# A change to a kernel

A Trainium2 kernel in raw Bass. Each change is traced through the code before it is run; then its result is given, and at the end why.

## The inputs

From the reference program:

~~~python
D_MODEL = 1024
BATCH = 1
SEQ = 256
DEPTH = 1
N_META = 16
S5_WIDTH = D_MODEL // 2
S5_GROUP = 16
S5_GROUPS = S5_WIDTH // S5_GROUP
S5_STATE = 64
DT_MIN = 1e-3
DT_MAX = 1e-1
M_HEADS = 4
M_DK = D_MODEL // 8
M_DV = D_MODEL // 4
M_QK_WIDTH = M_HEADS * M_DK
M_V_WIDTH = M_HEADS * M_DV
M_CHUNK = 64
CONV_WIDTH = 4
D_FF = 4 * D_MODEL
ALPHA = (2.0 * DEPTH) ** 0.25
BETA = (8.0 * DEPTH) ** -0.25
LN_EPS = 1e-5
IN_SIZES = (S5_WIDTH, M_QK_WIDTH, M_QK_WIDTH, M_V_WIDTH, M_V_WIDTH, M_HEADS, M_HEADS, D_MODEL, D_MODEL)
IN_WIDTH = sum(IN_SIZES)
F_GATE_OFFSET = S5_WIDTH + 2 * M_QK_WIDTH + 2 * M_V_WIDTH + M_HEADS
MIX_WIDTH = D_MODEL
HEAD_DIM = 64
ATTN_WIDTH = MIX_WIDTH // 2
N_Q_HEADS = ATTN_WIDTH // HEAD_DIM
N_KV_HEADS = 2
KV_WIDTH = N_KV_HEADS * HEAD_DIM
TOK_WIDTH = MIX_WIDTH - ATTN_WIDTH
N_TOK_HEADS = TOK_WIDTH // HEAD_DIM
N_IN = ATTN_WIDTH + 2 * KV_WIDTH + 2 * TOK_WIDTH
CHUNK = 128
Q_BLOCK = 128
GRID_W = 64
ROPE_THETA = 10000.0
D_FF_2 = 2816
def setup_inputs(seed=0):
    out = dict(first_inputs(seed))
    for name, value in second_inputs(seed + 1).items():
        if name != "x":
            out[name + "_2"] = value
    return out
def setup_inputs(seed=0):
    import zlib
    import numpy as np
    out = dict(_drawn_inputs(seed))
    spreads = {}
    factors = {'qk_conv_b': 8.0,
     's5_lambda_re': 64.0,
     's5_lambda_im': 59.976,
     's5_log_dt': 61.296,
     's5_b_re': 64.0,
     's5_b_im': 64.0,
     's5_c_re': 64.0,
     's5_c_im': 64.0,
     'm_norm_g': 7.538,
     'b_up': 4.402,
     'b_ada_2': 3.815,
     'g_norm1_2': 3.943,
     'g_q_2': 8.0,
     'g_k_2': 8.0,
     'g_tok_v_2': 7.664,
     'b_s_2': 64.0,
     'g_attn_out_2': 5.027,
     'g_tok_out_2': 5.008,
     'g_norm2_2': 3.797,
     'b_conv_2': 8.0}
    for name, (base, spread) in spreads.items():
        noise = np.random.default_rng([zlib.crc32(name.encode()), seed]).standard_normal(out[name].shape)
        drawn = base * np.exp(spread * noise) if base else spread * noise
        out[name] = __import__('jax').numpy.asarray(drawn.astype(out[name].dtype))
    for name, factor in factors.items():
        out[name] = (out[name] * factor).astype(out[name].dtype)
    return out
~~~

## The kernel

This version passes the check below. Parts that the changes do not touch are left out, as marked.

~~~python
from contextlib import ExitStack
import concourse.bass as bass
from concourse import mybir
F32 = mybir.dt.float32
F32R = mybir.dt.float32r
ACT = mybir.ActivationFunctionType
ALU = mybir.AluOpType
AX = mybir.AxisListType
P = 128
D = 1024
KD = D // P
SEQ = 256
META = 16
TOK = SEQ + META
NT = SEQ // P
S5W, S5G, S5H, S5P = 512, 32, 16, 64
NS5 = S5G * S5P // P
CH = S5W // P
STEP = 4
NCK = TOK // STEP
MCK = META // STEP
HEADS, DK, DV = 4, 128, 256
# ... lines 23 to 31 left out
LN_EPS = 1e-5
# ... lines 33 to 58 left out
COLS = {}
# ... lines 60 to 71 left out
NGATE = 32 + HEADS
C_ID, C_ONE, C_BLK, C_ROT, C_SWAP, C_MASK, C_T = 0, 128, 256, 384, 512, 640, 768
C_ONE_ = C_T + NCK
NCONST = C_ONE_ + 1
# ... lines 76 to 84 left out
SCORES_AT = (27, 31, 35, 38)
# ... lines 86 to 89 left out
class Steps:
    def __init__(self, eng, sem):
        self.eng, self.sem, self.n, self.at = eng, sem, 0, None
    def __call__(self, ins):
        ins.then_inc(self.sem, 1)
# ... lines 95 to 101 left out
def two_blocks(nc: bass.Bass, A: dict, out: bass.AP):
    with ExitStack() as ctx:
# ... lines 104 to 112 left out
        res = sb("res", [P, KD, TOK])
        cols = sb("cols", [P, NCOL])
        cst = sb("cst", [P, NCONST])
# ... lines 116 to 135 left out
        zre, zim = (b[:, :, :].rearrange("p s (i h) -> p s i h", i=STEP) for b in (btr, bti))
# ... lines 137 to 147 left out
        rest_of_tab = sb("rest_of_tab", [P, NS5 * 2 * TOK - 2 * 4 * SEQ - 3 * KD * SEQ])
        ph1 = ExitStack()
        tg_s = sb("tg_s", [P, KD, SEQ], F32, ph1)
        tg_oc = sb("tg_oc", [P, NS5 * (STEP + 1) * 2 * S5H], F32, ph1)
        tg_o = tg_oc[:, 0:KD * SEQ].rearrange("p (k t) -> p k t", k=KD)
        cpr = tg_oc[:, :].rearrange("p (s b h) -> p s b h", s=NS5, b=STEP + 1)
        vtk = sb("vtk", [P, 3, HEADS, DV + 1], F32, ph1)
        qkT = sb("qkT", [P, 8, TOK + 3], F32, ph1)
        uT = sb("uT", [P, CH, STEP, NCK], F32, ph1)
        hraw = sb("hraw", [P, NT, HEADS, DV + 1], F32, ph1)
        swork = sb("swork", [P, 4, TOK], F32, ph1)
        sA, sB = swork[:, 0:2, :], swork[:, 2:4, :]
        zz = sb("zz", [P, 2, TOK], F32, ph1)
        xst = sb("xst", [P, 2, 4, SEQ // STEP], F32, ph1)
        cv = sb("cv", [P, 2, TOK], F32, ph1)
        vr = sb("vr", [P, 2, TOK], F32, ph1)
        eepp = sb("eepp", [P, 1280], F32, ph1)
        ee, pp = eepp[:, 0:640], eepp[:, 640:1280]
        s5m = eepp[:, 0:1024].rearrange("p (n s h) -> p n s h", n=4, s=NS5)
        y4 = btr[:, :, 0:SEQ // STEP]
        rows = sb("rows", [HEADS, 4, TOK], F32, ph1)
        wg = xst[:, :, :, :].rearrange("p a q j -> p (a q j)")[:, 0:KD * NGATE].rearrange("p (k g) -> p k g", k=KD)
        bg = sb("bg", [HEADS, 2], F32, ph1)
        sel = sb("sel", [HEADS, HEADS, P], F32, ph1)
        aT = sb("aT", [P, 3, HEADS], F32, ph1)
        floor = sb("floor", [P, NT, HEADS], F32, ph1)
        hst = sb("hst", [P, 6], F32, ph1)
        hmv = sb("hmv", [P, NT, HEADS, 2], F32, ph1)
        hsm = sb("hsm", [P, 4, NT, HEADS], F32, ph1)
        early = hraw[:, :, :, :].rearrange("p t h e -> p (t h e)")
        toep = early[:, 0:2048].rearrange("p (s r) -> p s r", s=NS5)
        cpi = sb("cpi", [P, NS5, STEP + 1, 2 * S5H], F32, ph1)
        sv = sb("sv", [P, 52, NS5], F32, ph1)
        skip = sb("skip", [2 * S5H, NS5, 2 * S5H], F32, ph1)
# ... lines 182 to 224 left out
        taps = sb("taps", [P, 3, 2, SEQ])
        ca, cb, cg = (taps[:, n] for n in range(3))
        flat = lambda t: t.rearrange("p a b -> p (a b)")
        y_tm = flat(res[:, :, :])[:, 0:NT * D].rearrange("p (t d) -> p t d", t=NT)
        gate1 = taps[:, 0:2].rearrange("p a b t -> p (a b t)")
        gate2, g_row, diag = flat(zv[:, :, :]), flat(wst[:, :, :]), flat(ws[:, :, :])
        pieces = [flat(b[:, :, :])[:, 0:512] for b in (qs, qg)]
        branch_rstd, ss, ss_bias, row_rstd = hb[:, 0:4], hb[:, 4:8], hb[:, 8:10], hb[:, 10:14]
        q_scale = hb[:, 16:32].rearrange("p (i t h) -> p i t h", i=QT, t=NT)
        heads2 = cst[:, C_BLK:C_BLK + P:HD]
        ps = ctx.enter_context(nc.psum_tensor("ps", [P, 8, 512], F32))
        landed = [sem(f"block_landed_{r}") for r in range(RING)]
        hi_done, lo_done, blk_done = sem("hi_done"), sem("lo_done"), sem("block_done")
        act_step, dve_step, pool_step = sem("act_step"), sem("dve_step"), sem("pool_step")
        S = {n: sem(n) for n in (
# ... lines 240 to 246 stand in the diff
            "cs_done", "e_done", "p_done", "num_done", "num_copied", "hvar", "hstd", "hnorm",
            "h_turned", "h_gated", "hm_f", "hm_hi", "hm_lo",
            "glu_t", "glu_ev", "mout_ev", "mix_hi", "mix_lo", "quarter_summed", "identities",
            "ada_used", "mod_mm", "mod_done", "silu_c", "f_relu", "f_hi", "f_lo",
            "mixing_landed", "ws_turned", "ws_copied", "y_turned", "y_copied", "row_diag", "row_mm", "row_ev",
            "z_act", "zv_turned", "zv_copied", "zv_ms", "zv_std", "zv_n", "mixed", "tok_pre", "tok_done", "tok_sq",
            "q_ev", "q_stat", "q_std", "b3_full", "b3_free", "v2_ev", "qk_ready",
# ... lines 254 to 262 left out
        LN = {what: sem(f"ln_{what}") for what in LN_BASE}
        def ln(tag, what, n=1):
            return LN[what], LN_BASE[what][("ln0", "n1", "n2", "r2", "out").index(tag)] + n
# ... lines 266 to 271 left out
        ident = cst[:, C_ID:C_ID + P]
        ones = cst[:, C_ONE:C_ONE + P]
# ... lines 274 to 277 left out
        sigk, expk, turnk, turns, aturns, sink, cosk = (sv[:, n:n + STEP] for n in (20, 24, 28, 32, 36, 40, 44))
        lre, lim = lam[:, 0], lam[:, 1]
        power = cols[:, COLS["power"][0]:COLS["power"][0] + 64].rearrange("p (k s) -> p k s", k=STEP)
        J = ((0, META), (META, META + P), (META + P, TOK))
        def y_s(c):
            return yT[:, c].rearrange("p i j -> p j i")
        def by_token(x):
            return x.rearrange("p (j i) -> p j i", i=STEP)
# ... lines 286 to 295 left out
        def _(sp):
            sp.dma_start(xt[1], A["x"][0, 0:P, :]).then_inc(S["x_landed"], 16)
            sp.dma_start(xt[2], A["x"][0, P:2 * P, :]).then_inc(S["x2_landed"], 16)
            sp.dma_start(xt[0][0:META, :], A["meta_tokens"]).then_inc(S["meta_landed"], 16)
            sp.dma_start(cst[:, :], A["consts"]).then_inc(S["consts_landed"], 16)
# ... lines 301 to 303 left out
            sp.dma_start(wg[:, :, :], A["w_gates"]).then_inc(S["gates_landed"], 16)
            sp.dma_start(bg[:, :], A["b_gates"]).then_inc(S["gates_landed"], 16)
            sp.dma_start(sel[:, :, :], A["sel"]).then_inc(S["gates_landed"], 16)
# ... lines 307 to 368 left out
        def _(pe):
# ... lines 370 to 391 left out
            def first_blocks(b, banks, ready, first=META, between=None):
                for m in range(KD):
# ... lines 394 to 396 left out
                    a, z = xh[:, m, first:TOK], xl[:, m, first:TOK]
                    for n in range(2):
# ... lines 399 to 401 left out
                        for q, (w, x) in enumerate(((w_hi, a), (w_hi, z), (w_lo, a))):
                            mm = nc.tensor.matmul(ps[:, banks[n], 0:TOK - first], w, x, start=(m == 0 and q == 0),
# ... lines 404 to 406 left out
            def stream(b, first_token, h=xh, l=xl, n=KD):
                evacuated(b)
                split_ready(b)
                product(ps[:, b % 2], TOK - first_token, b % RING,
                        [(k, h[:, k, first_token:TOK], l[:, k, first_token:TOK]) for k in range(n)],
# ... lines 412 to 414 left out
            def turn_x(k):
                if k >= 6:
                    pe.wait_ge(LN["h"], k - 5)
                for n, (a, z) in enumerate(J):
                    mm = nc.tensor.transpose(ps[:, LN0_BANK[k], a:z], xt[n][0:z - a, k * P:(k + 1) * P], ident[0:z - a, 0:z - a])
                mm.then_inc(LN["turned"], 1)
            for k in range(4):
                turn_x(k)
            first_blocks(B_U, (0, 1), lambda k: (LN["lo"], k + 1), 0, lambda k: turn_x(k + 4) if k < 4 else None)
# ... lines 424 to 431 stand in the diff
                if n == 0:
                    pe.wait_ge(S["c_plain"], 4)
# ... lines 434 to 458 stand in the diff
                                              start=True, stop=True)
                mm.then_inc(S["s5_in"], 1)
            def s5_out(c):
# ... lines 462 to 468 stand in the diff
                    o, s = ps[:, 4, q * n:(q + 1) * n], 4 * c + q
                    for part, cp in enumerate((cpr, cpi)):
                        nc.tensor.matmul(o, cp[:, s, 1:STEP + 1, :].rearrange("p b h -> p (b h)"), xst[:, part, q, :],
                                         start=(part == 0), stop=False)
                    mm = nc.tensor.matmul(o, toep[:, s, :], u4[:, s, MCK:NCK], start=False, stop=True)
                mm.then_inc(S["s5_y"], 1)
            def turn_gates():
                pe.wait_ge(S["rows_done"], 1)
                for n, (a, z) in enumerate(J):
                    nc.tensor.transpose(ps[0:z - a, 6, 4 * n:4 * n + 4], rows[:, 0, a:z], ident[0:HEADS, 0:HEADS])
                for n in range(NT):
                    a, z = J[1 + n]
                    mm = nc.tensor.transpose(ps[:, 6, 12 + 4 * n:16 + 4 * n], rows[:, 3, a:z], ident[0:HEADS, 0:HEADS])
                mm.then_inc(S["a_turned"], 1)
# ... lines 483 to 489 stand in the diff
                    mm = nc.tensor.transpose(ps[0:z - a, V_BANK[e % 2], n * P:(n + 1) * P], vr[:, e % 2, a:z], ident)
                mm.then_inc(S["v_turned"], 1)
            def scores(h):
                if h == 0:
                    pe.wait_ge(S["a_copied"], 1)
                    pe.wait_ge(S["v_copied"], 8)
                else:
                    pe.wait_ge(S["e_done"], h)
# ... lines 498 to 509 stand in the diff
                nc.tensor.matmul(ps[0:META, 7, 0:SEQ], k[:, 0:META], q[:, META:TOK], start=True, stop=True)\
                    .then_inc(S["cs_done"], 1)
            def numerators(h, t):
                pe.wait_ge(S["p_done"], h + 1)
                if h == 0:
                    pe.wait_ge(pool_step, 1)
                if (h, t) == (1, 0):
# ... lines 517 to 520 left out
                nc.tensor.matmul(o, pp[0:META, 384 + t * P:384 + (t + 1) * P], vtk[0:META, 0, h, :], start=True, stop=False)
# ... lines 522 to 525 left out
            for b in range(B_V, B_GLU):
                stream(b, 0 if b < B_GS else META)
                if b in S5_PREP_AT:
                    s5_prep(S5_PREP_AT.index(b))
                if b in S5_OUT_AT:
                    s5_out(S5_OUT_AT.index(b))
                if b in S5_IN_AT:
                    s5_in(S5_IN_AT.index(b))
# ... lines 534 to 537 left out
                if b in SCORES_AT:
                    scores(SCORES_AT.index(b))
                if b - 2 in SCORES_AT:
                    numerators(SCORES_AT.index(b - 2), 0)
                if b - 3 in SCORES_AT:
                    numerators(SCORES_AT.index(b - 3), 1)
            def turn_heads(m):
                h, half = m // 2, m % 2
                if m == 0:
                    pe.wait_ge(S["hnorm"], NT * HEADS)
                if m >= 2:
                    pe.wait_ge(S["h_gated"], m - 1)
                for t in range(NT):
                    mm = nc.tensor.transpose(ps[:, 5 + m % 2, t * P:(t + 1) * P], hraw[:, t, h, half * P:(half + 1) * P], ident)
                mm.then_inc(S["h_turned"], 1)
            def add_residual(t, n, banks, first=False):
                for m in range(KD):
                    nc.tensor.matmul(ps[:, banks[t][m // 4], (m % 4) * P:(m % 4 + 1) * P], res[:, m, META + t * P:META + (t + 1) * P],
                                     scaled_id[:, n, :], start=(first and m % 4 == 0), stop=False, skip_group_check=True)
            pe.wait_ge(S["y_lo"], CH)
            for b in range(B_GLU, B_MOUT):
# ... lines 559 to 564 left out
                if b == B_GLU:
                    pe.wait_ge(S["identities"], 2)
                    add_residual(1, 0, WO_BANKS, first=True)
                    pe.wait_ge(S["num_copied"], NT * HEADS)
                    add_residual(0, 0, WO_BANKS, first=True)
                turn_heads(b - B_GLU)
            for b in range(B_MOUT, B_WO):
                stream(b, META)
            def rows_in(b, h, l, banks, first=False):
                for t in range(NT):
                    a, z = h[:, t * P:(t + 1) * P], l[:, t * P:(t + 1) * P]
                    for n, (x, w) in enumerate(((a, wh), (a, wl), (z, wh))):
                        for half in range(2):
                            mm = nc.tensor.matmul(ps[:, banks[t][half], :], x, w[:, b % RING, half * 512:(half + 1) * 512],
                                                  start=(first and n == 0), stop=False, skip_group_check=True)
                mm.then_inc(blk_done, 1)
            def last_rows(b, tiles, banks, ready):
                for t in range(NT):
                    for half in range(2):
                        for k, (h, l) in enumerate(tiles):
# ... lines 585 to 588 left out
                            for n, (x, w) in enumerate(((a, wh), (a, wl), (z, wh))):
                                mm = nc.tensor.matmul(ps[:, banks[t][half], :], x, w[:, (b + k) % RING, half * 512:(half + 1) * 512],
                                                      start=False, stop=(k == 1 and n == 2), skip_group_check=True)
# ... lines 592 to 595 left out
            def turn_normed(tag, ready):
                for t in range(NT):
                    for half in range(2):
                        pe.wait_ge(*ready[2 * t + half])
                        for m in (4 * half, 4 * half + 2, 4 * half + 1, 4 * half + 3):
                            bank, at = turned_at(tag, m)
                            mm = nc.tensor.transpose(ps[:, bank, at + t * P:at + (t + 1) * P], xn[:, t, m * P:(m + 1) * P], ident)
# ... lines 603 to 706 left out
            def k_stat():
                pe.wait_ge(S["q_ev"], 1)
                nc.tensor.matmul(ps[:, 2, 0:SEQ], cst[:, C_BLK:C_BLK + P], qs[:, 0, :], start=True, stop=True).then_inc(S["q_stat"], 1)
# ... lines 710 to 885 left out
        def _(act):
# ... lines 887 to 898 left out
            nc.scalar.activation(dt, span("log_dt"), ACT.Exp).then_inc(S["half_done"], 1)
# ... lines 900 to 904 left out
            for k in range(KD):
                act.wait_ge(LN["turned"], k + 1)
                nc.scalar.activation(res[:, k, :], ps[:, LN0_BANK[k], 0:TOK], ACT.Identity, bias=col("ln0_b", k),
# ... lines 908 to 910 left out
            def growth():
                act.wait_ge(S["phase_done"], 1)
                nc.scalar.activation(tanh, sigma, ACT.Tanh, scale=0.5).then_inc(S["half_done"], 1)
                act.wait_ge(S["phase_done"], 2)
                nc.scalar.activation(expk, sigk, ACT.Exp).then_inc(S["half_done"], 1)
                nc.scalar.activation(sinh_, turns[:, 0, :], ACT.Sin, scale=HALF_TURN).then_inc(S["half_done"], 1)
                nc.scalar.activation(sink, turns, ACT.Sin, scale=2 * HALF_TURN).then_inc(S["half_done"], 1)
                nc.scalar.activation(cosk, aturns, ACT.Sin, scale=-2 * HALF_TURN, bias=half_pi).then_inc(S["half_done"], 1)
            def plain_c():
                act.wait_ge(S["gates_landed"], 64)
                act.wait_ge(S["c_cleared"], 2)
                for g in range(2):
                    r, hh = slice(64 * g, 64 * g + 64), slice(S5H * g, S5H * (g + 1))
                    nc.scalar.copy(cpr[r, :, 0, hh], s5m[r, 2]).then_inc(S["c_plain"], 1)
                    nc.scalar.copy(cpi[r, :, 0, hh], s5m[r, 3]).then_inc(S["c_plain"], 1)
            def tables():
                act.wait_ge(S["phase_done"], 3)
                nc.scalar.activation(tab[:, 1, :], tab[:, 1, :], ACT.Sin, scale=2 * HALF_TURN).then_inc(S["tables_done"], 1)
                nc.scalar.activation(tab[:, 0, :], tab[:, 0, :], ACT.Sin, bias=half_pi, scale=-2 * HALF_TURN)\
                    .then_inc(S["tables_done"], 1)
            def turned_copies(n):
                act.wait_ge(S["z_turned"], n + 1)
# ... lines 933 to 945 stand in the diff
            def gate_rows():
                act.wait_ge(S["gates_landed"], 64)
                for g in range(2):
# ... lines 949 to 954 stand in the diff
                nc.scalar.activation(rows[:, 2, :], rows[:, 2, :], ACT.Ln, bias=1.0).then_inc(S["ln_done"], 1)
            def evac(b):
                if b >= B_GLU:
                    return
                act.wait_ge(blk_done, b + 1)
                p_ = ps[:, b % 2, 0:TOK]
                if b < B_V:
                    nc.scalar.activation(uT[:, b], p_.rearrange("p (j i) -> p i j", i=STEP), ACT.Identity, bias=col("b_in", b))\
                        .then_inc(S["u_ev"], 1)
                elif b < B_Q:
# ... lines 965 to 967 left out
                    nc.scalar.activation(vr[:, e % 2, :], p_, ACT.Identity, bias=col("b_in", b)).then_inc(S["v_ev"], 1)
                elif b < B_GS:
# ... lines 970 to 972 left out
                    nc.scalar.activation(qkT[:, t, 3:], p_, ACT.Identity, bias=col("b_in", b)).then_inc(S["qk_ev"], 1)
                else:
                    first, dst, name = ((B_GS, tg_s, "gs_ev"), (B_O, tg_o, "o_ev"), (B_GM, tg_m, "gm_ev"))[(b - B_GS) // 8]
                    if first == B_O:
                        act.wait_ge(S["s5_y"], (SEQ * (b - B_O + 1) - 1) // (4 * (STEP + 1) * 2 * S5H) + 1)
                    nc.scalar.activation(dst[:, b - first, :], ps[:, b % 2, 0:SEQ], ACT.Tanh, bias=hb[:, b - B_GS:b - B_GS + 1],
                                         scale=0.5).then_inc(S[name], 1)
            def silu(t):
                act.wait_ge(S["conv_done"], t + 1)
                nc.scalar.activation(qkT[:, CONV_ORDER[t], 0:TOK], cv[:, t % 2, :], ACT.Silu).then_inc(S["silu_done"], 1)
            def v_copy(e):
                h, half = e // 2, e % 2
                act.wait_ge(S["v_turned"], e + 1)
                step(nc.scalar.copy(vtk[0:META, 0, h, half * P:(half + 1) * P], ps[0:META, V_BANK[e % 2], 0:P]))
# ... lines 987 to 1003 stand in the diff
            for b in range(B_U, B_GLU):
                if b - 1 in SCORES_AT:
                    decay(SCORES_AT.index(b - 1))
                if b - 3 in SCORES_AT:
                    num_copy(SCORES_AT.index(b - 3), 0)
                if b - 4 in SCORES_AT:
                    num_copy(SCORES_AT.index(b - 4), 1)
# ... lines 1011 to 1015 left out
                if b == 1:
                    growth()
                if b == 11:
                    tables()
                if b == 4:
                    plain_c()
                if b == 3:
# ... lines 1023 to 1028 stand in the diff
                    act.wait_ge(S["a_turned"], 1)
                    nc.scalar.activation(floor[:, :, :].rearrange("p t h -> p (t h)"), ps[:, 6, 12:20], ACT.Exp)\
                        .then_inc(S["floor_done"], 1)
                if b in SILU_AT:
                    silu(SILU_AT.index(b))
                if b == SILU_AT[-1]:
                    nc.scalar.activation(sc[:, :], span("c"), ACT.Silu).then_inc(S["silu_c"], 1)
                if B_V + 2 <= b < B_V + 10:
# ... lines 1037 to 1045 left out
            def gate_heads(m):
# ... lines 1047 to 1049 left out
                nc.scalar.activation(xh[:, m, META:TOK], tg_o[:, m, :], ACT.Identity, scale=col("m_norm_g", m)).then_inc(S["hm_hi"], 1)
# ... lines 1051 to 1074 left out
            def token_norm(tag, banks, eps_col, b):
                def root(t):
                    act.wait_ge(*ln(tag, "var", t + 1))
                    nc.scalar.activation(tstd[:, t, 0:1], tmv[:, t, 1:2], ACT.Sqrt, bias=eps_col).then_inc(LN["std"], 1)
                def normed(t, half):
                    nc.scalar.activation(xn[:, t, half * 512:(half + 1) * 512], ps[:, banks[t][half], :], ACT.Identity,
                                         bias=tstd[:, t, 1:2], scale=tstd[:, t, 0:1]).then_inc(LN["norm_act"], 1)
# ... lines 1082 to 1089 left out
            y = res[:, :, META:TOK]
            token_norm("n1", WO_BANKS, eps[:, 0:1], B_F1 - 1 + AHEAD)
            def split(tag, dst, g_of, b_of):
                for m in range(KD):
                    bank, at = turned_at(tag, m)
                    act.wait_ge(*ln(tag, "turned", turns_needed(m)))
                    nc.scalar.activation(dst[:, m, :], ps[:, bank, at:at + SEQ], ACT.Identity, bias=b_of(m), scale=g_of(m))\
# ... lines 1097 to 1105 left out
            def relu_block(b, j, t=0, i=0):
# ... lines 1107 to 1109 left out
                bias = cols[:, bass.ds(i * 8 + (COLS["b_up"][0] + j), 1)]
                nc.scalar.activation(relu[:, j % 2, :], ps[:, up_bank(j), 0:SEQ], ACT.Relu, bias=bias).then_inc(S["f_relu"], 1)
# ... lines 1112 to 1142 left out
            nc.scalar.activation(std[:, :], ps[:, 1, 0:SEQ], ACT.Sqrt, bias=eps[:, 2:3]).then_inc(NORM["std"], 1)
# ... lines 1144 to 1151 left out
            for n in range(2):
                act.wait_ge(S["ws_turned"], n + 1)
                nc.scalar.copy(wst[:, 4 * n:4 * n + 4, :].rearrange("p h q -> p (h q)"), ps[:, 2 + n, :]).then_inc(S["ws_copied"], 1)
            def exps(h):
# ... lines 1156 to 1158 left out
                for t in range(NT):
                    nc.scalar.activation(prob[:, h % 2, t, :], ps[:, 6 + h % 2, t * SEQ:(t + 1) * SEQ], ACT.Exp,
                                         bias=smax[:, h, 1, t:t + 1], scale=q_scale[:, h // 2, t, h % 2:h % 2 + 1],
# ... lines 1162 to 1165 left out
            def probt_copy(h):
# ... lines 1167 to 1169 left out
                nc.scalar.copy(probt[:, h % 2, :, :].rearrange("p s t -> p (s t)"), ps[:, 4 + h % 2, :]).then_inc(S["pt_copied"], 1)
            def zv_copy(c):
# ... lines 1172 to 1174 left out
                nc.scalar.copy(zvt[:, c, :], ps[:, 2 + c, :]).then_inc(S["zv_copied"], 1)
            def q_std(first):
                act.wait_ge(S["q_stat"], first + 3)
                nc.scalar.activation(hb[:, 16 + 4 * first:24 + 4 * first], ps[:, 2, 256 + 4 * first:264 + 4 * first], ACT.Sqrt,
                                     bias=eps[:, 2:3]).then_inc(S["q_std"], 1)
# ... lines 1180 to 1198 left out
            for b in range(B_IN2, B_OUT2):
# ... lines 1200 to 1203 left out
                if n == 7:
                    for half in range(2):
                        act.wait_ge(S["row_mm"], half + 1)
                        nc.scalar.copy(gate1[:, half * 512:(half + 1) * 512], ps[:, 4 + half, :]).then_inc(S["row_ev"], 1)
# ... lines 1208 to 1211 left out
                if n == 11:
                    act.wait_ge(S["q_stat"], 1)
                    nc.scalar.activation(qstd[:, 0, :], ps[:, 2, 0:SEQ], ACT.Sqrt, bias=eps[:, 2:3]).then_inc(S["q_std"], 1)
# ... lines 1215 to 1232 left out
                elif n == 2 * QT:
                    nc.scalar.copy(vv[:, :], p_).then_inc(S["v2_ev"], 1)
# ... lines 1235 to 1277 left out
            def centre_taps(j, i, which, b=None):
# ... lines 1279 to 1283 left out
                w, bias = (cols[:, bass.ds(i * 4 + (COLS[n][0] + o + off + j), 1)] for n, o in (("conv2_w", 2 * KF2), ("conv2_b", 0)))
# ... lines 1285 to 1329 left out
        def _(dve):
# ... lines 1331 to 1344 left out
            for n, name in ((1, "x_landed"), (2, "x2_landed"), (0, "meta_landed")):
# ... lines 1346 to 1352 left out
                ins = V.tensor_scalar(lnr[0:r, n, 1:2], lnmv[0:r, n, 1:2], LN_EPS, None, ALU.add)
            ins.then_inc(LN["var"], 1)
# ... lines 1355 to 1360 left out
            def split(tag, src, first):
# ... lines 1362 to 1365 left out
                for m in range(KD):
                    dve.wait_ge(*ln(tag, "h", m + 1))
                    V.tensor_copy(xh[:, m, first:TOK], src[:, m, :]).then_inc(LN["hi"], 1)
# ... lines 1369 to 1376 left out
            def phases(k):
                if k == 0:
                    dve.wait_ge(S["half_done"], 1)
                    step(V.tensor_tensor(sv[:, 0:2], span("lam_re lam_im").rearrange("p (a s) -> p a s", a=2),
                                         dt[:, None, :].to_broadcast([P, 2, NS5]), ALU.mult))
                    dve.sem_inc(S["phase_done"], 1)
                    V.tensor_tensor(sigk, sigma[:, None, :].to_broadcast([P, STEP, NS5]), power, ALU.mult).then_inc(dve_step, 1)
                    step.n += 1
                if k == 1:
                    step(V.tensor_scalar(near, theta, 1.0 / TWO_PI, ROUND, ALU.mult, ALU.add))
                    step(V.tensor_scalar(near, near, ROUND, None, ALU.subtract))
                if k in (2, 3):
                    for part in ((PI_A, PI_B), (PI_C,))[k - 2]:
                        step(V.scalar_tensor_tensor(theta, near, -part, theta, ALU.mult, ALU.add))
                if k == 3:
                    step(V.tensor_scalar(turn1, theta, 1.0 / TWO_PI, None, ALU.mult))
                if k == 4:
                    step(V.tensor_tensor(turnk, turn1[:, None, :].to_broadcast([P, STEP, NS5]), power, ALU.mult))
                    step(V.tensor_scalar(aturns, turnk, ROUND, ROUND, ALU.add, ALU.subtract))
                if k == 5:
                    step(V.tensor_tensor(turns, turnk, aturns, ALU.subtract))
                if k == 6:
                    step(V.scalar_tensor_tensor(aturns, turns, -1.0, turns, ALU.mult, ALU.max))
                    dve.sem_inc(S["phase_done"], 1)
                if k == 7:
                    step(V.tensor_tensor(lam2, span("lam_re lam_im"), span("lam_re lam_im"), ALU.mult))
                    step(V.tensor_tensor(norm2, lam2[:, 0:NS5], lam2[:, NS5:2 * NS5], ALU.add))
# ... lines 1404 to 1409 left out
            V.tensor_tensor(skip[:, :, :], ident[0:2 * S5H, None, 0:2 * S5H].to_broadcast([2 * S5H, NS5, 2 * S5H]),
                            span("s5_d")[0:2 * S5H, :, None].to_broadcast([2 * S5H, NS5, 2 * S5H]), ALU.mult)
            u, f = tab[:, 0, :], tab[:, 1, :]
            tmp = swork_flat
            def angles(n):
                if n == 0:
                    step(V.tensor_tensor(u.rearrange("p (s j) -> p s j", s=NS5), cst[:, None, C_T:C_T + NCK].to_broadcast([P, NS5, NCK]),
                                         turn1[:, :, None].to_broadcast([P, NS5, NCK]), ALU.mult))
                    step(V.tensor_scalar(tmp, u, ROUND, ROUND, ALU.add, ALU.subtract))
                else:
                    step(V.tensor_tensor(f, u, tmp, ALU.subtract))
                    V.scalar_tensor_tensor(u, f, -1.0, f, ALU.mult, ALU.max).then_inc(S["phase_done"], 1)
            def eigenvalues():
                dve.wait_ge(S["half_done"], 6)
# ... lines 1424 to 1426 left out
                V.tensor_scalar(hyp, tanh, -1.0, 1.0, ALU.mult, ALU.add)
# ... lines 1428 to 1431 left out
                step(V.scalar_tensor_tensor(e_re, sq_half, -2.0, e_re, ALU.mult, ALU.add))
                V.tensor_tensor(by_re, e_pair, span("lam_re")[:, None, :].to_broadcast([P, 2, NS5]), ALU.mult)
                step(V.tensor_tensor(by_im, e_pair, span("lam_im")[:, None, :].to_broadcast([P, 2, NS5]), ALU.mult))
                V.tensor_tensor(f_pair[:, 0], by_re[:, 0], by_im[:, 1], ALU.add)
                step(V.tensor_tensor(f_pair[:, 1], by_re[:, 1], by_im[:, 0], ALU.subtract))
                step(V.tensor_tensor(f_pair, f_pair, norm2[:, None, :].to_broadcast([P, 2, NS5]), ALU.mult))
                V.tensor_tensor(st0, lre[:, 3::-1, :], f_pair[:, 0:1, :].to_broadcast([P, STEP, NS5]), ALU.mult)
                step(V.tensor_tensor(st1, lim[:, 3::-1, :], f_pair[:, 1:2, :].to_broadcast([P, STEP, NS5]), ALU.mult))
                step(V.tensor_tensor(fac[:, 0], st0, st1, ALU.subtract))
                V.tensor_tensor(st0, lre[:, 3::-1, :], f_pair[:, 1:2, :].to_broadcast([P, STEP, NS5]), ALU.mult)
                step(V.tensor_tensor(st1, lim[:, 3::-1, :], f_pair[:, 0:1, :].to_broadcast([P, STEP, NS5]), ALU.mult))
                V.tensor_tensor(fac[:, 1], st0, st1, ALU.add)
# ... lines 1444 to 1448 left out
            HALF = NS5 // 2
            w = [swork_flat[:, n * 512:(n + 1) * 512].rearrange("p (s k h) -> p s k h", s=HALF, k=STEP) for n in range(2)]
            def power_products(n):
# ... lines 1452 to 1455 left out
                if n == 4:
                    dve.wait_ge(S["phase_done"], 3)
                for k in range(2):
                    ins = V.tensor_tensor(w[k], s5m[:, mat + k, hs, None, :].to_broadcast([P, HALF, STEP, S5H]),
                                          x[k][:, :, hs].rearrange("p k s -> p s k")[:, :, :, None].to_broadcast([P, HALF, STEP, S5H]),
                                          ALU.mult)
                step(ins)
            def power_sums(n):
# ... lines 1464 to 1466 left out
                if n == 2:
                    dve.wait_ge(S["c_cleared"], 2)
                for g in range(2):
                    r, hh = slice(64 * g, 64 * g + 64), slice(S5H * g, S5H * (g + 1))
                    o = (zre[r, hs, :, hh], zim[r, hs, :, hh], cpr[r, hs, 1:, hh], cpi[r, hs, 1:, hh])[n % 4]
                    ins = V.tensor_tensor(o, w[0][r], w[1][r], ALU.add if n % 4 == 3 else ALU.subtract)
                if n % 2:
                    ins.then_inc(S["powers_done"], 1)
                    dve.wait_ge(S["powers_done"], n // 2 + 1)
                else:
                    step(ins)
            def decays():
# ... lines 1479 to 1485 stand in the diff
                dve.wait_ge(S["ln_done"], 1)
                step(V.tensor_tensor(rows[:, 1, :], rows[:, 1, :], rows[:, 2, :], ALU.subtract))
                one = cst[0:HEADS, C_ONE_:C_ONE_ + 1].to_broadcast([HEADS, TOK])
                step(V.tensor_tensor_scan(rows[:, 3, :], one, rows[:, 1, :], 0.0, ALU.mult, ALU.add))
                step(V.tensor_tensor(rows[:, 0, :], rows[:, 0, :], rows[:, 3, :], ALU.subtract))
                step(V.tensor_tensor_scan(rows[:, 2, :], rows[:, 0, :], rows[:, 0, :], 0.0, ALU.max, ALU.max))
                step(V.scalar_tensor_tensor(rows[:, 3, :], rows[:, 3, :], -1.0, rows[:, 2, :], ALU.mult, ALU.subtract))
                V.tensor_scalar(rows[:, 2, :], rows[:, 2, :], -1.0, None, ALU.mult).then_inc(S["rows_done"], 1)
            def rotated(x, c):
                return tab[:, 0:2, c * TOK:(c + 1) * TOK] if x == 0 else tab[:, ::-1, c * TOK:(c + 1) * TOK]
            def scan_in(c):
                dve.wait_ge(S["s5_in"], c + 1)
                if c == 0:
                    dve.wait_ge(S["tables_done"], 2)
                bu = ps[:, 2:4, 0:TOK]
# ... lines 1501 to 1506 left out
                V.tensor_tensor(sB[:, 0, :], sB[:, 1, :], sB[:, 0, :], ALU.add).then_inc(dve_step, 1)
                step.n += 2
                dve.wait_ge(dve_step, step.n)
            def scan_out(c):
                r = rad[:, 4 * c:4 * c + 4, :].rearrange("p s j -> p (s j)")
                V.tensor_tensor_scan(zz[:, 0, :], r, sA[:, 0, :], 0.0, ALU.mult, ALU.add).then_inc(dve_step, 1)
                V.tensor_tensor_scan(zz[:, 1, :], r, sB[:, 0, :], 0.0, ALU.mult, ALU.add).then_inc(dve_step, 1)
# ... lines 1514 to 1525 left out
                V.tensor_tensor(xst[:, 0], sP[:, 0], sP[:, 1], ALU.add)
                V.tensor_tensor(xst[:, 1], sQ[:, 1], sQ[:, 0], ALU.subtract).then_inc(S["s5_x"], 1)
                dve.wait_ge(S["s5_x"], c + 1)
            def conv(n):
                t = CONV_ORDER[n]
                dve.wait_ge(S["qk_ev"], t + 1)
                if n >= 2:
                    dve.wait_ge(S["silu_done"], n - 1)
                a = cv[:, n % 2, :]
                step(V.tensor_scalar(a, qkT[:, t, 3:3 + TOK], col("conv_w", 8 * 3 + t), col("conv_b", t), ALU.mult, ALU.add))
                for w_ in range(2, -1, -1):
                    ins = V.scalar_tensor_tensor(a, qkT[:, t, w_:w_ + TOK], col("conv_w", 8 * w_ + t), a, ALU.mult, ALU.add)
# ... lines 1538 to 1543 stand in the diff
                    dve.wait_ge(S["num_done"], NT * h)
                sc = DK ** -0.5
                V.scalar_tensor_tensor(pp[:, 0:384], ps[:, 6, 0:384], sc, ee[:, 0:384], ALU.mult, ALU.mult)
                V.scalar_tensor_tensor(pp[0:META, 384:640], ps[0:META, 7, 0:SEQ], sc, ee[0:META, 384:640], ALU.mult, ALU.mult)\
                    .then_inc(S["p_done"], 1)
            def head_stat(h):
                for t in range(NT):
                    dve.wait_ge(S["num_copied"], NT * h + t + 1)
                    step(V.bn_stats(hst[:, :], hraw[:, t, h, 0:DV]))
                    step(V.bn_aggr(hmv[:, t, h, :], hst[:, :]))
            for b in range(B_U, B_GLU):
                if 1 <= b < 9:
                    (power_products if b % 2 else power_sums)((b - 1) // 2)
                if b in (9, 10):
                    angles(b - 9)
                if 11 <= b < 19:
                    (power_products if b % 2 else power_sums)((b - 3) // 2)
                if b == 6:
                    forget_rows()
                if b == 20:
# ... lines 1564 to 1569 stand in the diff
                    scan_out(S5_IN_AT.index(b - 2))
                if b in CONV_AT:
                    conv(CONV_AT.index(b))
                if b == 23:
                    dve.wait_ge(S["floor_done"], 1)
                    V.tensor_copy(aT[0:META, 0, :], ps[0:META, 6, 0:4])
                    V.tensor_copy(aT[:, 1:3, :].rearrange("p j h -> p (j h)"), ps[:, 6, 4:12]).then_inc(S["a_copied"], 1)
                if b - 2 in SCORES_AT:
                    weigh(SCORES_AT.index(b - 2))
                if b - 5 in SCORES_AT:
                    head_stat(SCORES_AT.index(b - 5))
                if b == 41:
                    V.tensor_scalar(scaled_id[:, 0, :], ident, 4 * ALPHA, None, ALU.mult).then_inc(S["identities"], 1)
                    V.tensor_scalar(scaled_id[:, 1, :], ident, ALPHA, None, ALU.mult).then_inc(S["identities"], 1)
                if b >= 4:
                    lo(b + AHEAD)
            head_stat(HEADS - 1)
            dve.wait_ge(S["num_copied"], NT * HEADS)
# ... lines 1588 to 1594 left out
            V.tensor_scalar(hsm[:, 1], hsm[:, 1], LN_EPS, None, ALU.add).then_inc(S["hvar"], 1)
# ... lines 1596 to 1598 left out
            for h in range(HEADS):
# ... lines 1600 to 1602 left out
            for b in range(B_GLU, B_MOUT):
# ... lines 1604 to 1608 left out
                V.scalar_tensor_tensor(tw[:, j % 2, :], tz[:, j % 2, :], 1.0, ps[:, b % 2, 0:SEQ], ALU.add, ALU.mult)\
                    .then_inc(S["glu_ev"], 1)
                dve.wait_ge(S["glu_ev"], j + 1)
                step(V.scalar_tensor_tensor(tg_s[:, j, :], tg_s[:, j, :], 1.0, tw[:, j % 2, :], ALU.add, ALU.mult))
                dve.wait_ge(S["h_turned"], j + 1)
                dve.wait_ge(S["o_ev"], j + 1)
                V.scalar_tensor_tensor(tg_o[:, j, :], tg_o[:, j, :], 1.0, ps[:, 5 + j % 2, 0:SEQ], ALU.add, ALU.mult)\
                    .then_inc(S["h_gated"], 1)
            for b in range(B_MOUT, B_WO):
# ... lines 1618 to 1622 left out
                step(V.scalar_tensor_tensor(tw[:, m % 2, :], tg_m[:, m, :], 1.0, ps[:, b % 2, 0:SEQ], ALU.add, ALU.mult))
                V.tensor_tensor(tg_s[:, m, :], tg_s[:, m, :], tw[:, m % 2, :], ALU.add).then_inc(S["mout_ev"], 1)
            for b in range(B_WO, B_F1 - 1):
                lo(b + AHEAD)
            y = res[:, :, META:TOK]
# ... lines 1628 to 1653 left out
            split("n1", y, META)
            def ada(n, acc_, t=0):
# ... lines 1656 to 1660 left out
                if k == 0:
                    ins = V.tensor_scalar(acc, w, sc[:, 0:1], None, ALU.mult)
                else:
                    ins = V.scalar_tensor_tensor(acc, w, sc[:, k:k + 1], acc, ALU.mult, ALU.add)
                ins.then_inc(S["ada_used"], 1)
            def mod_out(p_, nth, i=0, bank=7):
                dve.wait_ge(S["mod_mm"], i + nth)
                V.tensor_tensor(mod[:, bass.ds(i * KD + p_ * KD, KD)], ps[:, bank, 0:KD],
                                cols[:, bass.ds(i * KD + (COLS["b_ada"][0] + p_ * KD), KD)], ALU.add).then_inc(S["mod_done"], 1)
# ... lines 1670 to 1699 left out
            def r1_low(m):
                dve.wait_ge(*norm("hi", m + 1))
                V.scalar_tensor_tensor(xl[:, m, META:TOK], tg_m[:, m, :], mod[:, M_SH1 + m:M_SH1 + m + 1], xh[:, m, META:TOK].bitcast(F32),
                                       ALU.add, ALU.subtract).then_inc(NORM["lo"], 1)
# ... lines 1704 to 1714 left out
            def q_finish(t):
# ... lines 1716 to 1722 left out
                ins = V.tensor_tensor(dst, dst, qrot[:, :], ALU.add)
                if t == 0:
# ... lines 1725 to 1727 left out
                    ins = V.tensor_tensor(dst, dst, qstd[:, 1, :], ALU.mult)
                ins.then_inc(S["qk_ready"], 1)
# ... lines 1730 to 1755 left out
            def add_part(q, t, dh, counts):
                dve.wait_ge(S["part_done"], parts[0])
                ins = V.tensor_tensor(y_tm[:, t, dh * 512:(dh + 1) * 512], y_tm[:, t, dh * 512:(dh + 1) * 512], pieces[q % 2], ALU.add)
                if counts:
                    ins.then_inc(S["y_sum"], 1)
# ... lines 1761 to 1895 left out
            for m in range(KD):
                V.scalar_tensor_tensor(ada_acc[:, 2, m * P:(m + 1) * P], ident, col("b_ada", (NMOD - 1) * KD + m),
                                       ada_acc[:, 2, m * P:(m + 1) * P], ALU.mult, ALU.add).then_inc(S["row_diag"], 1)
# ... lines 1899 to 1910 left out
            for t in range(NT):
                for half in range(2):
# ... lines 1913 to 1920 left out
                    V.tensor_tensor(z, z, f, ALU.add).then_inc(S["y_sum"], 1)
# ... lines 1922 to 1929 left out
        def _(pool):
# ... lines 1931 to 1934 left out
            G.memset(cpr, 0.0).then_inc(S["c_cleared"], 1)
            G.memset(cpi[:, :, :, :], 0.0).then_inc(S["c_cleared"], 1)
            G.memset(toep, 0.0).then_inc(S["c_cleared"], 1)
# ... lines 1938 to 1983 left out
def kernel(**inputs):
# ... lines 1985 to 1987 left out
    I = {k: np.asarray(v) for k, v in inputs.items()}
# ... lines 1989 to 2052 left out
    sel = np.zeros((HEADS, HEADS, P), f)
    for h in range(HEADS):
        sel[h, h] = 1.0
# ... lines 2056 to 2078 left out
~~~

## The check

Each version is built for the chip and then run in the instruction-level simulator with its race detector on. The run must end, and the outputs must be finite and agree with the reference within bounds. A version can fail by a data race, a semaphore race, a deadlock, NaN or inf, wrong values, a read of memory that it has not written, or a refusal by the build. The simulator fills memory that was never written with NaN and refuses most reads of bytes that still belong to an earlier tile.

## Change 1, to the kernel above

~~~diff
--- before.py
+++ after.py
@@ -240,7 +240,7 @@
             "x_landed", "x2_landed", "meta_landed", "lam_landed", "cols_landed", "consts_landed", "gates_landed",
             "stored",
             "cleared", "c_cleared", "respread", "y4_ev",
-            "half_done", "phase_done", "c_plain", "tables_done", "powers_done", "z_turned", "bt_done",
+            "half_done", "phase_done", "c_plain", "tables_done", "powers_done", "z_turned", "bt_done", "toep_done", "masked",
             "gate_mm", "gate_ev", "abs_f", "ln_done", "rows_done", "a_turned", "a_copied", "floor_done",
             "u_ev", "qk_ev", "conv_done", "silu_done", "v_ev", "v_turned", "v_copied", "gs_ev", "o_ev", "gm_ev",
             "s5_in", "s5_free", "s5_x", "s5_y", "y_hi", "y_act", "y_lo",
@@ -424,8 +424,11 @@
             for b in range(B_U + 2, B_V):
                 stream(b, 0)
             pe.wait_ge(S["gates_landed"], 64)
-            for k in range(KD):
-                mm = nc.tensor.matmul(ps[0:NGATE, 6, 0:TOK], wg[:, k, :], res[:, k, :], start=(k == 0), stop=(k == KD - 1))
+            for k in range(KD // 2):
+                for half in range(2):
+                    n = KD // 2 * half + k
+                    mm = nc.tensor.matmul(ps[64 * half:64 * half + NGATE, 6, 0:TOK], wg[:, n, :], res[:, n, :],
+                                          start=(k == 0), stop=(k == KD // 2 - 1))
             mm.then_inc(S["gate_mm"], 1)
             def s5_prep(n):
                 pe.wait_ge(S["powers_done"], 2 * (n // 2 + 1))
@@ -434,25 +437,25 @@
                 if n == 3:
                     pe.wait_ge(S["v_copied"], 8)
                 elif n:
-                    pe.wait_ge(S["bt_done"], 3 * n)
+                    pe.wait_ge(S["bt_done"], 2 * n)
                 for part, z in enumerate((zre, zim)):
                     for q in range(4):
                         nc.tensor.transpose(ps[:, PREP_BANKS[n][part], q * P:(q + 1) * P], z[:, 4 * n + q].rearrange("p i h -> p (i h)"), ident)
-                nc.tensor.matmul(ps[2 * S5H * n:2 * S5H * (n + 1), 4, :].rearrange("p (q r) -> p q r", q=4)[:, :, 0:2 * S5H],
-                                 ident[0:2 * S5H, 0:2 * S5H], skip[:, 4 * n:4 * n + 4, :], start=True, stop=False,
-                                 skip_group_check=True)
+                for part, (z, cp) in enumerate(((zre, cpr), (zim, cpi))):
+                    for q in range(4):
+                        nc.tensor.matmul(ps[32 * q:32 * q + 32, 4, n * P:(n + 1) * P], z[:, 4 * n + q, STEP - 1, :],
+                                         cp[:, 4 * n + q, 0:STEP, :].rearrange("p b h -> p (b h)"),
+                                         start=(part == 0), stop=False, skip_group_check=True)
                 for q in range(4):
-                    for part, (z, cp) in enumerate(((zre, cpr), (zim, cpi))):
-                        mm = nc.tensor.matmul(ps[2 * S5H * n:2 * S5H * (n + 1), 4, q * P:(q + 1) * P], z[:, 4 * n + q, STEP - 1, :],
-                                              cp[:, 4 * n + q, 0:STEP, :].rearrange("p b h -> p (b h)"),
-                                              start=False, stop=(q == 3 and part == 1), skip_group_check=True)
+                    mm = nc.tensor.matmul(ps[32 * q:32 * q + 32, 4, n * P:n * P + 2 * S5H], ident[0:2 * S5H, 0:2 * S5H],
+                                          skip[:, 4 * n + q, :], start=False, stop=True, skip_group_check=True)
                 mm.then_inc(S["z_turned"], 1)
             def s5_in(c):
                 if c == 0:
                     pe.wait_ge(S["respread"], 256)
                 else:
                     pe.wait_ge(S["s5_free"], c)
-                pe.wait_ge(S["bt_done"], 3 * max(c + 1, 3))
+                pe.wait_ge(S["bt_done"], 2 * max(c + 1, 3))
                 for n, bt in enumerate((btr, bti)):
                     for q in range(4):
                         mm = nc.tensor.matmul(ps[:, 2 + n, q * NCK:(q + 1) * NCK], bt[:, 4 * c + q, :], u4[:, 4 * c + q, :],
@@ -462,7 +465,7 @@
                 if c:
                     pe.wait_ge(S["y4_ev"], c)
                 else:
-                    pe.wait_ge(S["bt_done"], 12)
+                    pe.wait_ge(S["toep_done"], 32)
                 pe.wait_ge(S["s5_x"], c + 1)
                 n = SEQ // STEP
                 for q in range(4):
@@ -483,7 +486,7 @@
             def turn_v(e):
                 pe.wait_ge(S["v_ev"], e + 1)
                 if e == 0:
-                    pe.wait_ge(S["gate_ev"], 2)
+                    pe.wait_ge(S["gate_ev"], 4)
                 if e >= 2:
                     pe.wait_ge(S["v_copied"], e - 1)
                 for n, (a, z) in enumerate(J):
@@ -498,12 +501,7 @@
                     pe.wait_ge(S["p_done"], h)
                     pe.wait_ge(S["num_copied"], NT)
                 pe.wait_ge(S["silu_done"], 2 * (h + 1))
-                for n, (tile, masked) in enumerate(((1, True), (2, False), (1, False), (2, True))):
-                    a, z = J[tile]
-                    o = ps[:, 5, n * P:(n + 1) * P]
-                    nc.tensor.matmul(o, sel[:, h, :], rows[:, 2, a:z], start=True, stop=not masked)
-                    if masked:
-                        nc.tensor.matmul(o, ident, cst[:, C_MASK:C_MASK + P], start=False, stop=True)
+                nc.tensor.matmul(ps[:, 5, 0:SEQ], sel[:, h, :], rows[:, 2, META:TOK], start=True, stop=True)
                 q, k = qkT[:, h], qkT[:, HEADS + h]
                 nc.tensor.matmul(ps[:, 6, 0:SEQ], k[:, META:META + P], q[:, META:TOK], start=True, stop=True)
                 nc.tensor.matmul(ps[:, 6, SEQ:SEQ + P], k[:, META + P:TOK], q[:, META + P:TOK], start=True, stop=True)
@@ -933,13 +931,12 @@
                 for k, dst in enumerate((btr, bti)):
                     nc.scalar.copy(dst[:, 4 * n:4 * n + 4, :].rearrange("p s r -> p (s r)"), ps[:, PREP_BANKS[n][k], :])\
                         .then_inc(S["bt_done"], 1)
-                if n == 0:
-                    act.wait_ge(S["c_cleared"], 3)
-                taps = ps[2 * S5H * n:2 * S5H * (n + 1), 4, :].rearrange("p (s r) -> p s r", s=4)
+            def toeplitz(half, q):
+                act.wait_ge(S["c_cleared"], 3)
+                taps = ps[32 * q:32 * q + 32, 4, 2 * P * half:2 * P * (half + 1)].rearrange("p (n r) -> p n r", n=2)
                 for i in range(STEP):
                     a = 2 * S5H * i
-                    ins = nc.scalar.copy(toep[a:a + 2 * S5H, 4 * n:4 * n + 4, a:P], taps[:, :, 0:P - a])
-                ins.then_inc(S["bt_done"], 1)
+                    nc.scalar.copy(toep[a:a + 2 * S5H, 8 * half + q:8 * half + 8:4, a:P], taps[:, :, 0:P - a]).then_inc(S["toep_done"], 1)
             def y4_copy(c):
                 act.wait_ge(S["s5_y"], c + 1)
                 nc.scalar.copy(y4[:, 4 * c:4 * c + 4, :], ps[:, 4, 0:SEQ].rearrange("p (s j) -> p s j", s=4)).then_inc(S["y4_ev"], 1)
@@ -949,6 +946,7 @@
                     act.wait_ge(S["gate_mm"], 1)
                     nc.scalar.activation(rows[:, g, :], ps[32 * g:32 * g + HEADS, 6, 0:TOK], ACT.Identity, bias=bg[:, g:g + 1])\
                         .then_inc(S["gate_ev"], 1)
+                    nc.scalar.copy(rows[:, 2 + g, :], ps[64 + 32 * g:64 + 32 * g + HEADS, 6, 0:TOK]).then_inc(S["gate_ev"], 1)
             def softplus_rows():
                 act.wait_ge(S["abs_f"], 1)
                 step(nc.scalar.activation(rows[:, 2, :], rows[:, 2, :], ACT.Exp, scale=-1.0))
@@ -987,17 +985,12 @@
                 nc.scalar.copy(vtk[:, 1:3, h, half * P:(half + 1) * P],
                                ps[:, V_BANK[e % 2], P:3 * P].rearrange("p (j e) -> p j e", j=2)).then_inc(S["v_copied"], 1)
             def decay(h):
-                act.wait_ge(S["cs_done"], h + 1)
-                if h == 0:
-                    act.wait_ge(S["a_copied"], 1)
-                else:
-                    act.wait_ge(S["p_done"], h)
-                nc.scalar.activation(ee[:, 0:256], ps[:, 5, 0:256], ACT.Exp, bias=aT[:, 1, h:h + 1])
-                nc.scalar.activation(ee[:, 256:384], ps[:, 5, 384:512], ACT.Exp, bias=aT[:, 2, h:h + 1])
-                for t, a in ((0, 256), (1, 128)):
-                    ins = nc.scalar.activation(ee[0:META, 384 + t * P:384 + (t + 1) * P], ps[0:META, 5, a:a + P], ACT.Exp,
-                                               bias=aT[0:META, 0, h:h + 1])
-                ins.then_inc(S["e_done"], 1)
+                act.wait_ge(S["masked"], 2 * h + 2)
+                nc.scalar.activation(ee[:, 0:128], ee[:, 0:128], ACT.Exp, bias=aT[:, 1, h:h + 1])
+                nc.scalar.activation(ee[:, 128:256], ps[:, 5, 128:256], ACT.Exp, bias=aT[:, 1, h:h + 1])
+                nc.scalar.activation(ee[:, 256:384], ee[:, 256:384], ACT.Exp, bias=aT[:, 2, h:h + 1])
+                nc.scalar.activation(ee[0:META, 384:640], ps[0:META, 5, 0:SEQ], ACT.Exp, bias=aT[0:META, 0, h:h + 1])\
+                    .then_inc(S["e_done"], 1)
             def num_copy(h, t):
                 act.wait_ge(S["num_done"], NT * h + t + 1)
                 nc.scalar.copy(hraw[:, t, h, :], ps[:, NUM_BANK[h], 0:DV + 1]).then_inc(S["num_copied"], 1)
@@ -1023,6 +1016,11 @@
                     gate_rows()
                 if b - 1 in S5_PREP_AT:
                     turned_copies(S5_PREP_AT.index(b - 1))
+                if 14 <= b < 18:
+                    toeplitz(0, b - 14)
+                if b in (20, 21):
+                    toeplitz(1, 2 * (b - 20))
+                    toeplitz(1, 2 * (b - 20) + 1)
                 if b - 1 in S5_OUT_AT:
                     y4_copy(S5_OUT_AT.index(b - 1))
                 if b == 21:
@@ -1479,7 +1477,8 @@
                 step(V.tensor_copy(rad[:, :, :], expk[:, 3, :, None].to_broadcast([P, NS5, NCK])))
                 step(V.memset(rad[:, :, 0:1], 0.0))
             def forget_rows():
-                dve.wait_ge(S["gate_ev"], 2)
+                dve.wait_ge(S["gate_ev"], 4)
+                step(V.tensor_tensor(rows[:, 0:2, :], rows[:, 0:2, :], rows[:, 2:4, :], ALU.add))
                 V.scalar_tensor_tensor(rows[:, 2, :], rows[:, 1, :], -1.0, rows[:, 1, :], ALU.mult, ALU.max).then_inc(S["abs_f"], 1)
                 step(V.tensor_scalar(rows[:, 1, :], rows[:, 1, :], 0.0, None, ALU.min))
             def gate_rows():
@@ -1538,6 +1537,13 @@
                     if w_:
                         step(ins)
                 ins.then_inc(S["conv_done"], 1)
+            def mask_decays(h):
+                dve.wait_ge(S["cs_done"], h + 1)
+                if h:
+                    dve.wait_ge(S["p_done"], h)
+                for t in range(NT):
+                    V.tensor_tensor(ee[:, 2 * t * P:2 * t * P + P], ps[:, 5, t * P:(t + 1) * P], cst[:, C_MASK:C_MASK + P], ALU.add)\
+                        .then_inc(S["masked"], 1)
             def weigh(h):
                 dve.wait_ge(S["e_done"], h + 1)
                 if h:
@@ -1564,6 +1570,8 @@
                     decays()
                 if b == 18:
                     gate_rows()
+                if b - 1 in SCORES_AT:
+                    mask_decays(SCORES_AT.index(b - 1))
                 if b - 1 in S5_IN_AT:
                     scan_in(S5_IN_AT.index(b - 1))
                 if b - 2 in S5_IN_AT:
~~~

### Trace

1. Hunks in order.
- Semaphore list: `toep_done` and `masked` are added.
- Gate product: two accumulations of four k each, into bank 6 at partitions 0..35 and 64..99.
- `s5_prep`: the bank 4 layout changes from quadrant n, column block q to quadrant q, column block n. The skip product moves last, and the `bt_done` wait goes from 3n to 2n.
- `s5_in`: waits on `bt_done` 2·max(c+1,3). `s5_out`: waits on `toep_done` 32.
- `turn_v`: waits on `gate_ev` 4.
- `scores`: one product into bank 5, columns 0:256.
- ACT `turned_copies`: loses the taps copies, and a new `toeplitz(half, q)` takes them.
- ACT `gate_rows`: two extra copies into `rows[:, 2:4]`.
- ACT `decay`: reads partly from `ee`.
- ACT loop: toeplitz at b = 14..17, 20 and 21.
- DVE `forget_rows`: one add.
- DVE `mask_decays`: new, called at `b - 1 in SCORES_AT`.

2. Gate product. NGATE = 36. k=0 writes n=0 and n=4, and k=3 writes n=3 and n=7, so all eight k are covered once. Does the second `start` clear the first group's bits? The Trainium skill's PSUM page makes the zero region the bank times the quadrants written. 36 partitions from 0 cover quadrants 0 and 1, and 36 from 64 cover quadrants 2 and 3. The groups are independent, and 64 is a legal output start. `mm` is the last product, and matmuls complete in order, so `gate_mm` covers both halves.

3. Gate rows. For g=0, ACT reads partitions 0..3 and 64..67; for g=1, 32..35 and 96..99. The destinations are `rows` 0, 2, 1 and 3, giving four `gate_ev` increments. The bias is added only on the first half. `forget_rows` waits for 4 and adds `rows[:, 2:4]` into `rows[:, 0:2]`. The next line overwrites `rows[:, 2]`; the add is wrapped in `step(...)`, whose body is partly left out but which other dependent DVE chains use as a completion wait. Both SBUF inputs start at partition 0. `turn_v(0)` also waits for 4, so bank 6 has been read before any reuse there.

4. Bits in `s5_prep`. For n=0, q=0, part 0 starts on partitions 0..31, columns 0..127; part 1 adds, and then skip adds on columns 0..31, where the bits are set. For n=1, part 0 with start clears the bits of the whole bank in quadrant q, including n=0's columns. Is n=0 harmed? Its three products were issued earlier, PSUM writes land in issue order, and only bits are cleared, so its data stays. n=3 works the same way on columns 384..511. Shapes: stationary [128,32], moving [128,128], output [32,128]; skip is [32,32] by [32,32]. All are legal, with output starts 0, 32, 64 and 96.

5. `toeplitz` indices. half=0, q=0 reads columns 0:256 as n=0,1 and writes s = 0 and 4. half=1, q=3 reads 256:512 and writes s = 11 and 15. Since s = 4n+q, both agree. Each call makes four copies with four increments; eight calls give 32, which is what `s5_out(0)` waits for. The memset of `toep` is covered by `c_cleared` 3, and the copies read columns that `s5_prep` wrote in full.

6. Are those reads behind the products? `toeplitz` has no `z_turned` wait, so it relies on `turned_copies(1)` and `turned_copies(3)` earlier on ACT. They run at `b - 1 in S5_PREP_AT`, ahead of toeplitz in the same trip. This needs `S5_PREP_AT[1]` ≤ 13 and `S5_PREP_AT[3]` ≤ 19. The tuple is left out. The chosen 14 and 20 fit (…, 13, …, 19).

7. Can `s5_prep(2)` write bank 4 while ACT still reads it in `toeplitz(0, 3)`? The columns differ, but bank and quadrant are the same, which the PSUM page calls a collision. The direct wait, `bt_done` 4, only covers `turned_copies(1)`. The other wait is `powers_done` 4. DVE's sums run at b = 2, 4, 6, 8, 12, 14, 16, 18, and odd n increments, so the fourth comes in DVE's trip 18, after `lo(17 + AHEAD)`. The low part needs the high part of the same weight block. `token_norm(..., B_F1 - 1 + AHEAD)` on ACT suggests that ACT makes the high parts, one per trip. If that copy stands at the end of ACT's trip 17, it follows `toeplitz(0, 3)` and orders it; at the head of the trip it orders only up to `toeplitz(0, 2)`. Those lines are left out. Trips 18 and 19 are free of toeplitz, which matches preps in those trips. This remains open.

8. The second half against bank 4: the next PE writer is `s5_out(0)`, held by `toep_done` 32. For a hang, `S5_OUT_AT[0]` would have to come before block 21's product, since ACT's trip 21 evacuates that block first. The scan must follow the sums at 18, and `decays()` runs at 20, so output before 21 is improbable. For c=0, `s5_in` waits for 6, which is the three preps' `btr`/`bti` copies; for c=3 it waits for 8, the total.

9. Scores and masks. Bank 5 columns 0:128 are queries of tile 1, and 128:256 of tile 2. `mask_decays` puts tile 1 plus mask in `ee[:, 0:128]` and tile 2 plus mask in `ee[:, 256:384]`. `decay` takes 128:256 unmasked with `aT[:, 1]`, 256:384 with `aT[:, 2]`, and meta from 0:256. This matches the old block map, where t=0 read block 2 (tile 1 unmasked) and t=1 read block 1 (tile 2 unmasked). The DVE add takes one PSUM input and one SBUF input, which is legal.

10. Orders around bank 5 and `ee`. DVE reads after `cs_done` h+1, whose increment sits on a later product. ACT waits for `masked` 2h+2, that is 2, 4, 6 and 8, so the two readers never meet in the bank. PE's next scores wait for `e_done` h. `ee` reuse: DVE waits for `p_done` h before overwriting, and ACT's writes follow through `masked`. The dropped `a_copied` wait in `decay` is carried by PE's own wait in `scores(0)`, then `cs_done`, then `masked`. Trips: masks at 28, 32, 36 and 39; weigh at 29, 33, 37 and 40. Could DVE block at 28 before a conv that PE needs? Only if that conv stood at 28 or later; `CONV_AT` is left out, and silu for head 0 must already precede ACT's decay at 28.

11. Weighing. Values, bits, counts and shapes hold. The riskiest new access is ACT's read of bank 4 in `toeplitz(0, 3)` against `s5_prep(2)`. It is plausibly closed by `pe.wait_ge(S["powers_done"], 2 * (n // 2 + 1))` behind `lo(b + AHEAD)`, but this is not proved by the printed lines. The forecast is a pass, with a PSUM bank race as the main alternative.

Verdict before the run: it passes the check (chance of passing: 63 in 100).

### Result

The version failed with a data race.

~~~text
PsumBankConflict: PSUM bank conflict (core 0): PE WRITE(ps) and the earlier Activation READ(ps) both use PSUM bank 4, partitions 96-127, and nothing orders them: the earlier instruction is Activation instruction #104 and engine PE is only synchronized with Activation instructions through #99.
Prior Instruction I-5763 : ACT TensorCopy out=[dt.float32@hraw_set+197856:[[2056, 32], [512, 2], [1, 32]]] in=[dt.float32@ps_set+395264:[[4096, 32], [128, 2], [1, 32]]]  update:S[toep_done]++1
Current Instruction I-1312 :  PE Matmult out=[dt.float32@ps_set+395520:[[4096, 32], [1, 128]]] in=[dt.float32@tg_oc_set+1760:[[2560, 128], [1, 128]], dt.float32@btr_set+1504:[[2048, 128], [1, 32]]] start_tensor_calc=True stop_tensor_calc=False tile_size=(128, 32) tile_position=(0, 96) 
~~~

## Trying a fix

Step 7 found this: the Activation read is `toeplitz(0, 3)`'s last copy; the PE write at column 256 is `s5_prep(2)`, `q == 3`, `part == 0`. `powers_done` orders only Activation through #99. PE needs `toep_done` 16 there, which covers #104 and `s5_prep(3)` too.

~~~diff
--- before.py
+++ after.py
@@ -439,4 +439,6 @@
                 elif n:
                     pe.wait_ge(S["bt_done"], 2 * n)
+                if n == 2:
+                    pe.wait_ge(S["toep_done"], 16)
                 for part, z in enumerate((zre, zim)):
                     for q in range(4):
~~~

Four calls of four increments make 16, so all first-half reads precede `s5_prep(2)`. A hang would need that prep before block 17; then `turned_copies(2)` would precede `toeplitz(0, 3)`, and the message shows the read came before the write. Later increments follow `z_turned` 4, after the wait. What remains is a hidden fault: `s5_out(0)` reaching its wait for 32 before block 21, or the mask order. A pass is likely. Chance of passing: 87 in 100.

The patched version passed the check.

The run confirms that waiting for all sixteen first-half copies removes the race without a hang; the patched version was not run on a chip. This is a cure. It also holds back the transposes of `s5_prep(2)`, which do not write bank 4. "`powers_done` orders only Activation through #99" is an inference: the message gives the count but names no carrier. That later increments follow `z_turned` 4 rests on the left-out `S5_PREP_AT`; the wait is safe without it, since Activation makes every later `toep_done` increment after the sixteen that the wait counts.

## Why change 1 failed

The PSUM page of the Trainium skill reports that a TensorE write overlapping a ScalarE read on one bank × quadrant raises `PSUM_COLLISION` and can return wrong data, even at disjoint columns. Before the change, the taps copies ended in a third `bt_done` increment, counted by `3 * n`, and preps 0, 1 and 2 used different quadrants. A chip is therefore at risk whenever the two accesses overlap (not run).

The trace in hindsight. Step 7 found the exact pair and rightly set disjoint columns aside. It then looked for an order in a side chain: `powers_done` behind `lo(b + AHEAD)`, behind a high part that ACT might write at the end of its trip. It left the point open, and said that a high part at the head of the trip would order only up to `toeplitz(0, 2)`; the message agrees with that weaker case. No printed line makes the chain an order on the copies of `toeplitz(0, 3)`, yet step 11 called it "plausibly closed" and forecast a pass.

The printed edit itself was the evidence. `ins.then_inc(S["bt_done"], 1)` after the taps copies was removed, `3 * n` became `2 * n`, and of the PE waits printed only `pe.wait_ge(S["toep_done"], 32)` in `s5_out` named the new semaphore. That wait comes after `s5_prep(2)`, for whose `btr`/`bti` copies `s5_in(0)` waits. The patched version puts a count of 16 in front of that prep.

That trips 18 and 19 hold no toeplitz call describes the placing of calls in ACT's program, which orders nothing between engines. Step 7's own count of `powers_done` (fourth increment in DVE's trip 18) is right, as are the 32 in step 5 and the bit argument in step 4.

To carry over. When copies out of a PSUM bank move to a new semaphore, or a new layout brings another engine's later access into their bank × quadrant, find for each such access an order behind the copies. That can be a wait on the new semaphore, a wait on the increment of a later compute instruction of the engine that makes the copies, or an earlier wait of either kind in the same queue. An order through other producers counts only where each link is shown to come after the last copy.
